# A change to a kernel

A Trainium2 kernel in Tile. Each change is traced through the code before it is run; then its result is given, and at the end why.

## The inputs

From the reference program:

~~~python
D_MODEL = 1024
BATCH = 1
SEQ = 512
DEPTH = 2
GRID_W = 64
CTX_LEN = 256
MIX_W = D_MODEL
FN_W = MIX_W // 4
FN_GROUPS = 4
FN_GD = FN_W // FN_GROUPS
NA_HD = 64
NA_W = 3 * MIX_W // 8
NA_HEADS = NA_W // NA_HD
NA_KH = 8
NA_KW = 16
GLA_HEADS = 4
GLA_V_W = MIX_W - FN_W - NA_W
GLA_DV = GLA_V_W // GLA_HEADS
GLA_QK_W = GLA_V_W // 2
GLA_DK = GLA_QK_W // GLA_HEADS
GLA_RANK = 16
GLA_GATE_NORM = 16.0
GLA_CHUNK = 64
ROPE_BASE = 10000.0
D_FF = ((8 * D_MODEL // 3 + 255) // 256) * 256
N_IN = FN_W + 3 * NA_W + 2 * GLA_QK_W + 2 * GLA_V_W + 2 * GLA_RANK
EPS = 1e-6
kernel_name = "hybrid_fnet_natten_gla_prefix_block"
F32 = jnp.float32
_drawn_inputs = setup_inputs
def setup_inputs(seed: int = 0) -> dict:
    key = jax.random.key(seed)
    ks = jax.random.split(key, 20)
    nrm = lambda k, shape, s: jax.random.normal(k, shape, F32) * s
    return {
        "x": nrm(ks[0], (BATCH, SEQ, D_MODEL), 1.0),
        "c": nrm(ks[1], (BATCH, D_MODEL), 1.0),
        "ctx": nrm(ks[2], (BATCH, CTX_LEN, D_MODEL), 1.0),
        "c_ctx": nrm(ks[3], (D_MODEL,), 1.0),
        "ada_w": nrm(ks[4], (DEPTH, D_MODEL, 6 * D_MODEL), 0.5 * D_MODEL ** -0.5),
        "ada_b": nrm(ks[5], (DEPTH, 6 * D_MODEL), 0.01),
        "norm_mix": 1.0 + nrm(ks[6], (DEPTH, D_MODEL), 0.02),
        "norm_ffn": 1.0 + nrm(ks[7], (DEPTH, D_MODEL), 0.02),
        "w_in": nrm(ks[8], (DEPTH, D_MODEL, N_IN), D_MODEL ** -0.5),
        "fnet_w": nrm(ks[9], (DEPTH, FN_W, FN_W), FN_W ** -0.5),
        "na_q_norm": 1.0 + nrm(ks[10], (DEPTH, NA_HD), 0.02),
        "na_k_norm": 1.0 + nrm(ks[11], (DEPTH, NA_HD), 0.02),
        "na_rpb": nrm(ks[12], (DEPTH, NA_HEADS, 2 * NA_KH - 1, 2 * NA_KW - 1), 0.1),
        "gla_alpha_w": nrm(ks[13], (DEPTH, 2, GLA_RANK, GLA_QK_W), GLA_RANK ** -0.5),
        "gla_alpha_b": nrm(ks[14], (DEPTH, 2, GLA_QK_W), 0.1),
        "gla_o_norm": 1.0 + nrm(ks[15], (DEPTH, GLA_DV), 0.02),
        "w_out": nrm(ks[16], (DEPTH, MIX_W, D_MODEL), MIX_W ** -0.5),
        "ffn_w1": nrm(ks[17], (DEPTH, D_MODEL, D_FF), D_MODEL ** -0.5),
        "ffn_w3": nrm(ks[18], (DEPTH, D_MODEL, D_FF), D_MODEL ** -0.5),
        "ffn_w2": nrm(ks[19], (DEPTH, D_FF, D_MODEL), D_FF ** -0.5),
    }
def setup_inputs(seed=0):
    import zlib
    import numpy as np
    out = dict(_drawn_inputs(seed))
    spreads = {}
    factors = {'ada_b': 3.68,
     'norm_mix': 7.434,
     'norm_ffn': 6.552,
     'na_q_norm': 8.0,
     'na_k_norm': 8.0,
     'na_rpb': 8.0,
     'gla_alpha_b': 7.155,
     'gla_o_norm': 8.0}
    for name, (base, spread) in spreads.items():
        noise = np.random.default_rng([zlib.crc32(name.encode()), seed]).standard_normal(out[name].shape)
        drawn = base * np.exp(spread * noise) if base else spread * noise
        out[name] = __import__('jax').numpy.asarray(drawn.astype(out[name].dtype))
    for name, factor in factors.items():
        out[name] = (out[name] * factor).astype(out[name].dtype)
    return out
~~~

## The kernel

This version passes the check below. Parts that the changes do not touch are left out, as marked.

~~~python
from contextlib import ExitStack
import numpy as np
import concourse.bacc as bacc
import concourse.bass as bass
import concourse.tile as tile
from concourse import mybir
from concourse.bass_utils import run_bass_kernel_spmd
F32 = mybir.dt.float32
F32R = mybir.dt.float32r
U32 = mybir.dt.uint32
AF = mybir.ActivationFunctionType
ALU = mybir.AluOpType
AX = mybir.AxisListType.X
PSUM = bass.MemoryType.PSUM
DM = 1024
KD = 8
TL, TC = 512, 256
DEPTH = 2
NFF = 22
EPS = 1e-6
NEG = -1e30
PACE = (((1,),(0,),(1,),(1,),(1,),(1,)),((0,),(1,),(1,),(0,)))
FF_PARTS = ((0, 8), (8, 15), (15, 22))
def _consts():
# ... lines 25 to 51 left out
    def dft(L):
        i = np.arange(L)
        th = 2 * np.pi * ((i[:, None] * i[None, :]) % L) / L
        return np.stack([np.cos(th), np.sin(th)]) / np.sqrt(L)
    c["dftc"] = dft(TC).reshape(2, 2, 128, TC).transpose(0, 2, 1, 3).astype(f)
    m = dft(TL)
    one = np.zeros((TL, 1))
# ... lines 59 to 78 left out
def _layout(inp):
    a = {k: np.asarray(v) for k, v in inp.items()}
    f = np.float32
    h = dict(_consts())
    kp = lambda w: w.reshape(KD, 128, -1).transpose(1, 0, 2)
    h["xt"] = kp(a["x"][0].T)
    h["cxt"] = kp(a["ctx"][0].T)
    h["cc"] = kp(np.stack([a["c"][0], a["c_ctx"]], 1))
    w = a["ada_w"].reshape(DEPTH, KD, 128, 3, 2048).transpose(0, 3, 1, 2, 4)
# ... lines 88 to 94 left out
    fx, nq, nk, nv, gq, gk, gv, gg, ga = np.split(w, pts[:-1], axis=2)
    tm = lambda z: z.reshape(DEPTH, 4, 2, 128, -1).transpose(0, 1, 3, 2, 4)
    h["wfx"] = tm(fx)
    h["wg0"] = tm(np.concatenate([gq, gk, ga], 2))
# ... lines 99 to 109 left out
    h["ogain"] = np.tile(a["gla_o_norm"], (1, 4)).reshape(DEPTH, 1, 384)
# ... lines 111 to 116 left out
    for i, (p, q) in enumerate(FF_PARTS):
        h[f"w2{i}"] = w[:, :, :, :, p:q]
    return {k: np.ascontiguousarray(v, dtype=f) for k, v in h.items()}
def hybrid_kernel(tc, d, out, dbg=None):
    nc = tc.nc
    ctx = ExitStack()
    V, S, G, T = nc.vector, nc.scalar, nc.gpsimd, nc.tensor
    def pool(stack, name, side=None, bufs=1, space=None):
        kw = {"space": space} if space is not None else {}
        if side:
            kw["side"] = side
        return stack.enter_context(tc.tile_pool(name=name, bufs=bufs, reuse_waits="tile", **kw))
    uid = [0]
    def mk(p, shape, dt=F32, tag=None, bufs=None):
        uid[0] += 1
        kw = {}
        if bufs:
            kw["bufs"] = bufs
        return p.tile(shape, dt, tag=tag or f"u{uid[0]}", name=f"{tag or 'u'}_{uid[0]}", **kw)
    def dump(name, ap):
        if dbg and name in dbg:
            nc.sync.dma_start(out=dbg[name], in_=ap)
    psp = pool(ctx, "psum", space=PSUM)
    PA = lambda: mk(psp, [128, 512], F32, "a", 3)
    PB = lambda: mk(psp, [128, 512], F32, "b", 2)
    PY = lambda: mk(psp, [128, 512], F32, "y", 1)
    PM = lambda: mk(psp, [128, 512], F32, "m", 2)
    turn = [0]
    def dense(kinds):
        turn[0] += 1
        return {"a": PA, "b": PB, "m": PM, "y": PY}[kinds[turn[0] % len(kinds)]]()
    def mm(o, l, r, start, stop):
        T.matmul(o, lhsT=l, rhs=r, start=start, stop=stop, skip_group_check=True)
    def mm3(o, lh, ll, rh, rl, start, stop):
        mm(o, lh, rh, start, False)
        mm(o, ll, rh, False, False)
        mm(o, lh, rl, False, stop)
    def tt(e, o, a, b, op):
        e.tensor_tensor(out=o, in0=a, in1=b, op=op)
    def stt(o, a, s, b, op0, op1):
        V.scalar_tensor_tensor(out=o, in0=a, scalar=s, in1=b, op0=op0, op1=op1)
    def act(o, i, f=AF.Identity, **kw):
        S.activation(out=o, in_=i, func=f, **kw)
    def split(src, h, l):
        act(h, src, AF.Copy)
        tt(V, l, src, h.bitcast(F32), ALU.subtract)
    cp = pool(ctx, "const", "left")
    def const(name, shape, dt=F32):
        t = mk(cp, shape, dt)
        nc.sync.dma_start(out=t, in_=d[name])
        return t
# ... lines 168 to 171 left out
    def open_x(name, ctx_too=True):
        st_ = ExitStack()
        xp = pool(st_, f"x{name}", "left")
        return st_, [mk(xp, [128, TL]) for _ in range(KD)], [mk(xp, [128, TC]) for _ in range(KD * ctx_too)]
    def load_x(xs, src):
        for k in range(KD):
            nc.sync.dma_start(out=xs[k], in_=src[:, k])
    xst, xl, xc = open_x("in")
    load_x(xl, d["xt"])
    c32 = mk(cp, [128, KD, 32])
    G.memset(c32, 0.0)
# ... lines 183 to 185 left out
    cu = mk(cp, [128, KD, 2])
    stt(cu, cth, 1.0, cin, ALU.add, ALU.mult)
    V.tensor_scalar(out=c32[:, :, 0:2], in0=cu, scalar1=0.5, scalar2=None, op0=ALU.mult)
    ident = const("ident", [128, 128])
    clock = [0]
    due = {}
    def later(lag, fn):
        due.setdefault(clock[0] + lag, []).append(fn)
    def tick():
        clock[0] += 1
        for fn in due.pop(clock[0], []):
            fn()
    def flush():
        while due:
            tick()
    modT = [mk(cp, [128, 2, 48]) for _ in range(DEPTH)]
    smod = [mk(cp, [128, 2, 2, KD]) for _ in range(DEPTH)]
    def ada_steps(l, qs, rawp, bufs, PS):
        chunks = [(q, k) for q in qs for k in range(KD)]
        def load(q, k):
            w = mk(rawp, [128, 4, 512], F32, "adaw", bufs)
            nc.sync.dma_start(out=w, in_=d["adaw"][3 * l + q - 1, k])
            return w
        nxt = load(*chunks[0])
        for n, (q, k) in enumerate(chunks):
            yield
# ... lines 212 to 214 left out
            for j in range(4):
                mm(ps[32 * j:32 * j + 32, :], c32[:, k, :], w[:, j, :], k == 0, k == KD - 1)
            if n + 1 < len(chunks):
                nxt = load(*chunks[n + 1])
            if k == KD - 1:
                ada_finish(l, q, ps, rawp, PS)
    def ada_finish(l, q, ps, rawp, PS):
        sb = mk(rawp, [128, 512], F32, "adas", 1)
        act(sb, ps, AF.Copy)
        tp = PS()
        for i in range(4):
            T.transpose(tp[:, 128 * i:128 * i + 128], sb[:, 128 * i:128 * i + 128], ident)
        v = tp.rearrange("p (i j s) -> p s i j", i=4, j=4)
        for s in range(2):
            tt(V, modT[l][:, s, 16 * q:16 * q + 16].rearrange("p (j i) -> p i j", i=4), v[:, s],
               adab[l][:, 16 * q:16 * q + 16].rearrange("p (j i) -> p i j", i=4), ALU.add)
            if q == 0:
                stt(smod[l][:, s, 0], modT[l][:, s, 8:16], 1.0, nmix[l], ALU.add, ALU.mult)
            if q == 2:
                stt(smod[l][:, s, 1], modT[l][:, s, 32:40], 1.0, nffn[l], ALU.add, ALU.mult)
    adab, nmix, nffn = [[mk(cp, [128, n]) for _ in range(DEPTH)] for n in (48, KD, KD)]
    def load_ada_consts(l):
        for lst, nm in ((adab, "adab"), (nmix, "nmix"), (nffn, "nffn")):
            nc.sync.dma_start(out=lst[l], in_=d[nm][l])
    drp = pool(ctx, "scratch", space=bass.MemoryType.DRAM)
    def ada_first(n, rawp, bufs):
        w = mk(rawp, [128, KD, 2, 128], F32, "adaw", bufs)
        nc.sync.dma_start(out=w, in_=d["ada0"][n])
        def products():
            ps = PA()
            for k in range(KD):
                for a in range(2):
                    g = 64 * a + 32 * (k % 2)
                    mm(ps[g:g + 32, 0:128], c32[:, k, :], w[:, k, a], k < 2, k >= KD - 2)
            sb = mk(rawp, [128, 128], F32, "adas", 2)
            act(sb, ps[:, 0:128], AF.Copy)
            return sb
        def finish(sb):
            tp = PA()
            T.transpose(tp[:, 0:128], sb, ident)
            v = tp[:, 0:128].rearrange("p (a r s) -> p s a r", a=2, r=2)
            red = mk(rawp, [128, 2, 2], F32, "adar", 2)
            V.tensor_reduce(out=red, in_=v[:, 0:2], op=ALU.add, axis=AX)
            tt(V, modT[0][:, :, n:16:8], red, adab[0][:, None, n:16:8].to_broadcast([128, 2, 2]), ALU.add)
            stt(smod[0][:, :, 0, n:n + 1], modT[0][:, :, 8 + n:9 + n], 1.0,
                nmix[0][:, None, n:n + 1].to_broadcast([128, 2, 1]), ALU.add, ALU.mult)
        return products, finish
    def norm_square(acc, xs, k, n, tp):
        if k == 0:
            act(acc, xs[0], AF.Square)
            return
        sq = mk(tp, [128, TL], F32, "nsq", 2)[:, :n]
        act(sq, xs[k], AF.Square)
        tt(G if n == TC else V, acc, acc, sq, ALU.add)
    def norm_acc(xs, n, tp):
        acc = mk(tp, [128, TL], F32, "nacc", 2)[:, :n]
        for k in range(KD):
            norm_square(acc, xs, k, n, tp)
        return acc, n
    def norm_stats(parts, tp):
        return norm_spread(norm_sums(parts, tp), tp)
    def norm_sums(parts, tp):
        acc, n = parts
        nt = n // 128
        sp = PA()
        for t in range(nt):
            mm(sp[:, t:t + 1], acc[:, 128 * t:128 * t + 128], ones[:, 0:1], t == 0, True)
        ms = mk(tp, [128, 4], F32, "nms", 2)
        V.tensor_scalar(out=ms[:, :nt], in0=sp[:, :nt], scalar1=1.0 / DM, scalar2=EPS, op0=ALU.mult, op1=ALU.add)
        rs = mk(tp, [128, 4], F32, "nrs", 2)
        tt(G, rs[:, :nt], ms[:, :nt], mhalf[:, :nt], ALU.pow)
        return rs, n
    def norm_spread(sums, tp):
        rs, n = sums
        rb = PA()
        for t in range(n // 128):
            dg = mk(tp, [128, 128], F32, "ndg", 4)
            V.tensor_scalar(out=dg, in0=ident, scalar1=rs[:, t:t + 1], scalar2=None, op0=ALU.mult)
            mm(rb[:, 128 * t:128 * t + 128], ones, dg, t == 0, True)
        return rb[:, :n]
    def norm_mod(items, tp):
        ts = [mk(tp, [128, TL], F32, "nt", 2)[:, :x.shape[-1]] for x, *_ in items]
        if items[0][4] is None:
            for t_, (x, sc, sh, h, _) in zip(ts, items):
                V.tensor_scalar(out=t_, in0=x, scalar1=sc, scalar2=sh, op0=ALU.mult, op1=ALU.add)
                split(t_, h[:, 0], h[:, 1])
            return
        for t_, (x, sc, sh, h, rb) in zip(ts, items):
            stt(t_, x, sc, rb, ALU.mult, ALU.mult)
            act(h[:, 0], t_, AF.Identity, bias=sh)
        for t_, (x, sc, sh, h, rb) in zip(ts, items):
            stt(h[:, 1], t_, sh, h[:, 0].bitcast(F32), ALU.add, ALU.subtract)
    def wraw(p, src, n, rb, cap):
        r = mk(p, [128, cap], F32, "raw", rb)[:, :n]
        nc.sync.dma_start(out=r, in_=src)
        return r
    def wsplit(p, r, shape, hb, cap, tag="whl"):
        n = int(np.prod(shape))
        hl = mk(p, [128, 2, cap], F32R, tag, hb)
        hh, ll = hl[:, 0, :n], hl[:, 1, :n]
        split(r, hh, ll)
        pat = {2: "p (a b) -> p a b", 3: "p (a b c) -> p a b c"}[len(shape)]
        kw = dict(zip("abc", shape))
        return hh.rearrange(pat, **kw), ll.rearrange(pat, **kw)
    def wload(p, src, shape, rb=2, hb=2, cap=None, tag="whl"):
        n = int(np.prod(shape))
        cap = cap or n
        return wsplit(p, wraw(p, src, n, rb, cap), shape, hb, cap, tag)
    def lconst(nm, l, shape):
        t = mk(cp, shape, F32, "l_" + nm, 1)
        src = d[nm][l]
        nc.sync.dma_start(out=t, in_=src.to_broadcast(shape) if nm == "ogain" else src)
        return t
    early = 0
    for l in range(DEPTH):
        last = l == DEPTH - 1
        ctx_q = not last
        tiles = [0, 1, 2, 3, 4, 5]
        qtiles = tiles if ctx_q else tiles[2:]
        scr = {n: mk(drp, [TL + TC, 384], F32, f"scr_{n}{l}") for n in "kvqg"}
        p1 = ExitStack()
        wp = pool(p1, f"w{l}", "right")
        hp = pool(p1, f"h{l}", "right")
        hc = [mk(hp, [128, 2, TC], F32R) for _ in range(KD)]
        hl = [mk(hp, [128, 2, TL], F32R) for _ in range(KD)]
        nst_ = ExitStack()
        np0 = pool(nst_, f"n{l}", "left")
        def item(xs, hs, s, rb, k):
            return xs[k], smod[l][:, s, 0, k:k + 1], modT[l][:, s, k:k + 1], hs[k], rb
        def modulate(xs, hs, s, rb):
            for k in range(KD):
                norm_mod([item(xs, hs, s, rb, k)], np0)
        def ht(k, part, i):
            if i < 2:
                return hc[k][:, part, 128 * i:128 * i + 128]
            return hl[k][:, part, 128 * i - 256:128 * i - 128]
        def wgroup(src, cols):
            return [wload(wp, src[i], (2, cols), 2, 5, 832) for i in range(4)]
        def token_major(ps, w, i, c0, k):
            wh, wl = w[k // 2]
            mm3(ps, ht(k, 0, i), ht(k, 1, i), wh[:, k % 2, c0:], wl[:, k % 2, c0:], k == 0, k == KD - 1)
        def first_projection():
            ada, raws, w, sb = [], [], [], {}
            def load(n):
                for _ in range(n):
                    if len(ada) == 3:
                        load_x(xc, d["cxt"])
                    ada.append(ada_first(len(ada), np0, 6))
                    if len(ada) == 1:
                        load_ada_consts(0)
                    if len(ada) % 2:
                        raws.append(wraw(wp, d["wg"][l, 0, len(raws)], 768, 2, 832))
            w_split = lambda: w.append(wsplit(wp, raws[len(w)], (2, 384), 5, 832))
            load(4)
            sums = norm_sums(norm_acc(xl, TL, np0), np0)
            sb[0] = ada[0][0]()
            rb, rbc = mk(np0, [128, TL], F32, "rb", 1), mk(np0, [128, TC], F32, "rbc", 1)
            ada[0][1](sb[0])
            spread = norm_spread(sums, np0)
            act(rb, spread, AF.Copy)
            ps = {i: p()[:, :384] for i, p in zip((2, 3, 4, 5, 0, 1), (PM, PM, PY, PB, PB, PA))}
            products = lambda tiles, ks: [token_major(ps[i], w, i, 0, k) for k in ks for i in tiles]
            accc = mk(np0, [128, TL], F32, "nacc", 2)[:, :TC]
            squared, modded, ready = 0, 0, []
            squares, mods = {2: 3, 3: 3, 4: 2}, {7: 4, 8: 4}
            for n in range(KD + 1):
                if 0 < n < KD:
                    ada[n][1](sb[n])
                if n + 1 < KD:
                    sb[n + 1] = ada[n + 1][0]()
                if n:
                    products((2, 3, 4, 5), (n - 1,))
                items = [item(xl, hl, 0, rb, n)] if n < KD else []
                new = list(range(modded, modded + mods.get(n, 0)))
                modded += len(new)
                items += [item(xc, hc, 1, rbc, k) for k in new]
                norm_mod(items[:1], np0)
                if n == 6:
                    spread = norm_spread(sumc, np0)
                if n % 2 == 0 and n < KD:
                    w_split()
                for z in range(1, len(items), 2):
                    norm_mod(items[z:z + 2], np0)
                for _ in range(squares.get(n, 0)):
                    norm_square(accc, xc, squared, TC, np0)
                    squared += 1
                if n == 5:
                    sumc = norm_sums((accc, TC), np0)
                products((0, 1), ready)
                ready = new
                if n == 6:
                    act(rbc, spread, AF.Copy)
                load(1 if len(ada) < KD else 0)
            products((0, 1), ready)
            return w, ps
        if l == 0:
            with tc.manual_schedule():
                w_first, ps_first = first_projection()
            load_ada_consts(1)
            tri = const("tri", [128, 4, 128])
            msk = const("msk", [128, 2, 128])
            ind = const("ind", [128, 2])
            rope = const("rope", [128, 4, 2, 48])
            d64 = const("d64", [128, 2, 128])
        else:
            with tc.high_priority(tc.cur_priority - early):
                rc_ = norm_stats(norm_acc(xc, TC, np0), np0)
            accl = norm_acc(xl, TL, np0)
            modulate(xc, hc, 1, rc_)
            w_first, ps_first = wgroup(d["wg"][l, 0], 384), {}
            for i in range(2):
                ps_first[i] = dense("mbmby")[:, :384]
                for k in range(KD):
                    token_major(ps_first[i], w_first, i, 0, k)
                accl = norm_spread(accl, np0) if i else norm_sums(accl, np0)
            modulate(xl, hl, 0, accl)
        nst_.close()
        xst.close()
        alpha = lconst("alpha", l, [33, 384])
        nag = lconst("nag", l, [128, 2])
        qg = mk(cp, [128, 1], F32, "qg", 1)
        stt(qg, nag[:, 0:1], 0.125, nag[:, 1:2], ALU.mult, ALU.mult)
        ogb = lconst("ogain", l, [128, 384])
        fnw = lconst("fnw", l, [128, 2, 256])
        tp = pool(p1, f"t{l}", "right")
        zst, gst, s1 = ExitStack(), ExitStack(), ExitStack()
        zp = pool(zst, f"z{l}", "left")
        gp = pool(gst, f"gla{l}", "left")
        s1p = pool(s1, f"gs{l}", "left")
        steps = ada_steps(0, (1, 2), s1p, 1, PA) if l == 0 else iter(())
        def group(src, cols, specs, evac, together=0, w=None, ps=None):
            w = w or wgroup(src, cols)
            ps = ps or {}
            for n, (i, c0) in enumerate(specs):
                if n == len(specs) - together:
                    for m, (j, cj) in enumerate(specs[n:]):
                        ps[j] = dense("mbmbya")[:, :cols - cj]
                    for k in range(KD):
                        for j, cj in specs[n:]:
                            token_major(ps[j], w, j, cj, k)
                if i not in ps:
                    ps[i] = dense("mbmby")[:, :cols - c0]
                    for k in range(KD):
                        token_major(ps[i], w, i, c0, k)
                tick()
                evac(i, ps[i])
                if i % 2:
                    next(steps, None)
        gqk = {}
        gv = {i: mk(gp, [128, 384], F32, f"gv{i}") for i in tiles}
        aT = mk(s1p, [33, 768])
        V.memset(aT[32:33, :], 1.0)
        def ev_qk(i, ps):
            gqk[i] = mk(gp, [128, 8, 48], F32, "gqk", 3)
            ga = mk(tp, [128, 32], F32, "ga", 3)
            if i >= 2:
                raw = mk(tp, [128, 8, 48], F32, "raw_qk", 1)
                act(raw.rearrange("p a b -> p (a b)"), ps[:, :384], AF.Copy)
                act(ga, ps[:, 384:416], AF.Copy)
                t = i - 2
                t1 = mk(tp, [128, 8, 48], F32, "rp1", 1)
                t2 = mk(tp, [128, 8, 48], F32, "rp2", 1)
                cb = rope[:, t, 0][:, None, :].to_broadcast([128, 8, 48])
                tt(G, t1, raw, cb, ALU.mult)
                r4 = raw.rearrange("p a (h u w) -> p a h u w", h=2, u=2)
                o4 = t2.rearrange("p a (h u w) -> p a h u w", h=2, u=2)
                s4 = rope[:, t, 1].rearrange("p (h u w) -> p h u w", h=2, u=2)
                for u in range(2):
                    tt(G, o4[:, :, :, u], r4[:, :, :, 1 - u],
                       s4[:, None, :, u].to_broadcast([128, 8, 2, 12]), ALU.mult)
                tt(G, gqk[i], t1, t2, ALU.add)
            else:
                c0 = 0 if ctx_q else 192
                act(gqk[i].rearrange("p a b -> p (a b)")[:, c0:], ps[:, 0:384 - c0], AF.Copy)
                act(ga, ps[:, 384 - c0:416 - c0], AF.Copy)
            def gate_T():
                tps = PA()
                T.transpose(tps[:32, 0:128], ga, ident)
                act(aT[0:32, 128 * i:128 * i + 128], tps[:32, 0:128], AF.Copy)
            later(1, gate_T)
            later(2, lambda: gate(i))
            later(4, lambda: decays(i))
            later(6, lambda: kvstate(i))
        both = [(i, 0) for i in tiles]
        qonly = [(i, 0) for i in qtiles]
        npad = 2
# ... lines 501 to 503 left out
        kin = {i: mk(gp, [128, 8, 64]) for i in qtiles}
        for t in kend + glp + list(qin.values()) + list(kin.values()):
            G.memset(t[:, :, 48:64], 0.0)
        st = {c: mk(gp, [128, 4, 96]) for c in range(12)}
        dec = mk(gp, [128, 6, 4, 2])
        v3 = lambda a: a.rearrange("p (a b) -> p a b", b=48)
        v4 = lambda a: a.rearrange("p (s a b) -> p s a b", s=2, a=4)
        p4 = lambda a: a[:, :, 0:48].rearrange("p (s a) b -> p s a b", s=2)
        def gate(i):
            zps = PA()[:, :384]
            mm(zps, aT[:, 128 * i:128 * i + 128], alpha, True, True)
            ab = mk(s1p, [128, 384], F32, "ab", 1)
            act(ab, zps, AF.Abs)
            act(ab, ab, AF.Exp, scale=-1.0)
            act(ab, ab, AF.Ln, bias=1.0)
            stt(glp[i % npad][:, :, 0:48], v3(zps), 0.0, v3(ab), ALU.min, ALU.subtract)
        def decays(i):
# ... lines 521 to 531 left out
            kb = gqk[i][:, 4:8][:, None].to_broadcast([128, 2, 4, 48])
            tt(V, p4(ke), kb, v4(ee), ALU.mult)
            if i in qtiles:
                bi = PA()[:, :384]
# ... lines 536 to 541 left out
                qb = gqk[i][:, 0:4][:, None].to_broadcast([128, 2, 4, 48])
                tt(V, p4(qin[i]), qb, v4(eb), ALU.mult)
                tt(V, p4(kin[i]), kb, v4(en), ALU.mult)
        def kvstate(i):
            ke = kend[i % npad]
            for ch in range(2):
                rows = slice(64 * ch, 64 * ch + 64)
                kv = PA()[:, :384]
                for dp in range(4):
                    for hh in range(2):
                        h = 2 * (dp % 2) + hh
                        mm(kv[64 * hh:64 * hh + 64, 96 * dp:96 * dp + 96], ke[rows, 2 * dp + hh],
                           gv[i][rows, 96 * h:96 * h + 96], dp == 0, True)
                act(st[2 * i + ch].rearrange("p a b -> p (a b)"), kv, AF.Copy)
        group(d["wg"][l, 0], 384, both if l else both[2:] + both[:2], lambda i, ps: act(gv[i], ps, AF.Copy),
              4 * l, w_first, ps_first)
        group(d["wg0"][l], 416, [(i, 0 if i in qtiles else 192) for i in tiles], ev_qk)
        order = [list(range(12)), [3, 2, 1, 0] + list(range(11, 3, -1))]
        prev = [{order[dr][n]: order[dr][n - 1] for n in range(1, 12)} for dr in range(2)]
        def headnorm(dst, ps):
            sq = mk(tp, [128, 384], F32, "hsq", 1)
            act(sq, ps, AF.Square)
            ss = mk(tp, [128, 6], F32, "hss", 2)
            V.tensor_reduce(out=ss, in_=sq.rearrange("p (h e) -> p h e", h=6), op=ALU.add, axis=AX)
            V.tensor_scalar(out=ss, in0=ss, scalar1=1.0 / 64, scalar2=EPS, op0=ALU.mult, op1=ALU.add)
            rs = mk(tp, [128, 6], F32, "hrs", 2)
            tt(G, rs, ss, mhalf[:, :6], ALU.pow)
            tt(V, dst.rearrange("p (h e) -> p h e", h=6), ps.rearrange("p (h e) -> p h e", h=6),
               rs[:, :, None].to_broadcast([128, 6, 64]), ALU.mult)
        def ev_scr(nm):
            def ev(i, ps):
                dst = mk(tp, [128, 384], F32, "nst", 2)
                if nm in "kq":
                    headnorm(dst, ps)
                elif nm == "v":
                    act(dst, ps, AF.Copy)
                else:
                    th = mk(tp, [128, 384], F32, "gth", 1)
                    act(th, ps, AF.Tanh, scale=0.5)
                    stt(th, th, 1.0, ps, ALU.add, ALU.mult)
                    tt(G, dst, th, ogb, ALU.mult)
                nc.sync.dma_start(out=scr[nm][128 * i:128 * i + 128], in_=dst)
            return ev
# ... lines 585 to 588 left out
        for n in range(1, 12):
            for dr in range(2):
                c, pr = order[dr][n], order[dr][n - 1]
                for pa in range(2):
                    dp = 2 * dr + pa
                    stt(st[c][:, dp], st[pr][:, dp], dec[:, c // 2, dp, c % 2:c % 2 + 1], st[c][:, dp],
                        ALU.mult, ALU.add)
        ze = [mk(zp, [128, 2, 258], F32R) for _ in range(2)]
        zo = [mk(zp, [128, 2, 256], F32R) for _ in range(2)]
        zc = [mk(zp, [128, 2, TC], F32R) for _ in range(2)] if ctx_q else None
        w = wgroup(d["wfx"][l], 256)
        for m in range(2):
            sl = slice(128 * m, 128 * m + 128)
            for (hs, n) in ((hc, TC), (hl, TL)):
                if hs is hc and not ctx_q:
                    continue
                ps = dense("mbmby")[:, :n]
# ... lines 606 to 608 left out
                tick()
                if hs is hc:
                    split(ps, zc[m][:, 0], zc[m][:, 1])
                    continue
                zf = mk(wp, [128, 832], F32, "raw", 2)[:, :TL]
                act(zf, ps, AF.Copy)
                fold = mk(wp, [128, 832], F32, "raw", 2)
                fe, fo = fold[:, 0:258], fold[:, 258:514]
                G.memset(fo[:, 0:1], 0.0)
                act(fe[:, 0:257:256], ps[:, 0:257:256], AF.Copy)
                tt(V, fe[:, 1:256], zf[:, 1:256], zf[:, 511:256:-1], ALU.add)
                tt(V, fo[:, 1:256], zf[:, 1:256], zf[:, 511:256:-1], ALU.subtract)
                split(fe[:, 0:257], ze[m][:, 0, 0:257], ze[m][:, 1, 0:257])
                split(fo, zo[m][:, 0], zo[m][:, 1])
        for _ in steps:
# ... lines 624 to 630 left out
        ygl = mk(yp, [128, 2, 3, TL], F32R)
        ygc = mk(yp, [128, 2, 3, TC], F32R) if ctx_q else None
        yfl = [mk(yp, [128, 2, TL], F32R) for _ in range(2)]
        yfc = [mk(yp, [128, 2, TC], F32R) for _ in range(2)] if ctx_q else None
        nap = pool(yst, f"nq{l}", "right")
        kn, vn, qn = {}, {}, {}
        def load_heads(p, nm, dst):
            grid = scr[nm][TC:].rearrange("(r c) f -> r c f", r=8)
            for j in range(6):
                if nm == "q" and j >= 4 and not ctx_q:
# ... lines 641 to 651 left out
        def features_of_heads(p, pr):
# ... lines 653 to 655 left out
            for src, dst, gain in ((kn, kt, None), (qn, qt, qg)):
                for (j0, nj) in ((0, 4), (4, 2)):
                    if src is qn and j0 and not ctx_q:
                        continue
                    sl = slice(128 * j0, 128 * (j0 + nj))
                    ps = PB()[:, :128 * nj]
                    for j in range(nj):
                        T.transpose(ps[:, 128 * j:128 * j + 128], src[j0 + j][:, cols], ident)
                    if gain is None:
                        split(ps, dst[:, 0, sl], dst[:, 1, sl])
                    else:
                        act(dst[:, 0, sl], ps, AF.Copy, scale=gain)
                        stt(dst[:, 1, sl], ps, gain, dst[:, 0, sl].bitcast(F32), ALU.mult, ALU.subtract)
            return qt, kt
# ... lines 670 to 677 left out
        NB = 2
        def out_tile(n, i):
# ... lines 680 to 683 left out
            for src, dst, sc in ((kin[i], kT, 1.0), (qin[i], qT, 48.0 ** -0.5)):
                ps = PB()
                for dp in range(4):
                    T.transpose(ps[:, 128 * dp:128 * dp + 128], src[:, 2 * dp:2 * dp + 2].rearrange("p a b -> p (a b)"),
                                ident)
                act(dst.rearrange("p a b -> p (a b)"), ps, AF.Copy, scale=sc)
            asum = mk(s2p, [128, 2, 2, 128], F32, "asum", NB)
            def scores_():
                am = [attm[n % 2], attb[n % 2]]
                for hh in range(2):
                    r = slice(64 * hh, 64 * hh + 64)
                    at = PA()
                    for dp in range(4):
                        mm(at[:, 128 * dp:128 * dp + 128], kT[r, dp], qT[r, dp], dp == 0, True)
                    for dr in range(2):
                        V.copy_predicated(am[dr][:, hh], msk[:, dr].bitcast(U32)[:, None].to_broadcast([128, 2, 128]),
                                          at[:, 256 * dr:256 * dr + 256].rearrange("p (a b) -> p a b", a=2))
                tt(G, asum, am[0], am[1], ALU.add)
            def outputs():
                sq = mk(s2p, [128, 384], F32, "osq", 1)
                oo = []
                for hh in range(2):
# ... lines 706 to 711 left out
                    for dr in range(2):
                        for pa in range(2):
                            dp = 2 * dr + pa
                            for ch in range(2):
                                c = 2 * i + ch
                                if c in prev[dr]:
                                    mm(o[64 * ch:64 * ch + 64, 96 * pa:96 * pa + 96],
                                       qT[r, dp, 64 * ch:64 * ch + 64], st[prev[dr][c]][r, dp], False, dr == 1)
                    act(sq[:, 192 * hh:192 * hh + 192], o, AF.Square)
                ss = mk(s2p, [128, 4], F32, "oss", 2)
                V.tensor_reduce(out=ss, in_=sq.rearrange("p (h e) -> p h e", h=4), op=ALU.add, axis=AX)
                V.tensor_scalar(out=ss, in0=ss, scalar1=4.0 / 96, scalar2=4.0 * EPS, op0=ALU.mult, op1=ALU.add)
                rs = mk(s2p, [128, 4], F32, "ors", 2)
                tt(G, rs, ss, mhalf[:, :4], ALU.pow)
                y = mk(s2p, [128, 384], F32, "oy", 2)
                for hh in range(2):
# ... lines 728 to 731 left out
                def to_features():
                    yt = PB()
                    for m in range(3):
                        T.transpose(yt[:, 128 * m:128 * m + 128], y[:, 128 * m:128 * m + 128], ident)
                    dst, t = (ygc, i) if i < 2 else (ygl, i - 2)
                    sl = slice(128 * t, 128 * t + 128)
                    split(yt[:, 0:384].rearrange("p (a b) -> p a b", a=3), dst[:, 0, :, sl], dst[:, 1, :, sl])
# ... lines 739 to 741 left out
        def fourier():
# ... lines 743 to 750 left out
            def features(t, parts, rows):
                ps = PY()
                for c, z in parts:
                    for k in range(2):
                        mm3(ps[:rows, 256 * c:256 * c + 256], z[k][:, 0, 128 * t:128 * t + rows],
                            z[k][:, 1, 128 * t:128 * t + rows], mw[:, 0, k, 256 * c:256 * c + 256],
                            mw[:, 1, k, 256 * c:256 * c + 256], k == 0 and c == 0, k == 1)
                n = 256 * len(parts)
                a = mk(fp, [128, 2, n], F32R, f"ab{n}", n // 256)
                split(ps[:rows, :n], a[:rows, 0, :n], a[:rows, 1, :n])
                return a
            if ctx_q:
                for t in range(2):
                    abt.append(features(t, ((0, zc), (1, zc)), 128))
                    yield
                ps = [PM()[:, :TC] for _ in range(2)]
                for c in range(2):
                    dh, dl = wload(fp, d["dftc"][c], (2, TC), 1, 2)
                    for t in range(2):
                        for m in range(2):
# ... lines 771 to 787 left out
            for m in range(2):
# ... lines 789 to 796 left out
                pe = mk(fp, [128, 258], F32, "pe", 1)
                act(pe[:, 0:256], ps[:, 0:256], AF.Copy)
                yy = mk(fp, [128, TL + 2], F32, "raw", 1)[:, :TL]
                act(yy[:, 0:257:256], ps[:, 0:257:256], AF.Copy)
                tt(V, yy[:, 1:256], pe[:, 1:256], ps[:, 257:512], ALU.add)
                tt(V, yy[:, 511:256:-1], pe[:, 1:256], ps[:, 257:512], ALU.subtract)
                split(yy, yfl[m][:, 0], yfl[m][:, 1])
                yield
# ... lines 805 to 816 left out
        def load_bias(p, h):
            bias[h] = bi = mk(p, [128, 3, 256], F32, "bias", 2)
            nc.sync.dma_start(out=bi[:, 0:2], in_=d["rpb"][l, h])
            G.memset(bi[:, 2], 0.0)
        for h in range(2):
            load_bias(nap, h)
        for _ in fn:
# ... lines 824 to 830 left out
        ynl = [mk(ynp, [128, 2, TL], F32R) for _ in range(3)]
        ync = [mk(ynp, [128, 2, TC], F32R) for _ in range(3)] if ctx_q else None
        wop = pool(yst, f"wo{l}", "right")
        xst, xl, xc = open_x(l, ctx_q)
        nst = ExitStack()
        np_ = pool(nst, f"na{l}", "left")
        load_heads(np_, "v", vn)
        if ctx_q:
            load_x(xc, d["cxt"])
        load_x(xl, xsrc if l else d["xt"])
        gm = lambda s, k: modT[l][:, s, 16 + k:17 + k]
        def wout(src, nk, streams, kinds, whole=False):
            nb, cap = (KD, 128 * nk) if whole else (2, 640)
            tag = "whl" + "w" * whole
            load = lambda m: wload(wop, src[m], (nk, 128), 2, nb, cap, tag)
            w = [load(m) for m in range(KD if whole else 1)]
            def product(m, ys, xs, s):
                wh, wl = w[m]
                ps = dense(kinds)[:, :xs[m].shape[-1]]
                for j in range(nk):
                    mm3(ps, wh[:, j], wl[:, j], ys[j][:, 0], ys[j][:, 1], j == 0, j == nk - 1)
                stt(xs[m], ps, gm(s, m), xs[m], ALU.mult, ALU.add)
            if whole:
                for n, st_ in enumerate(streams):
# ... lines 855 to 858 left out
            for m in range(KD):
                if m < KD - 1:
                    w.append(load(m + 1))
                for n, st_ in enumerate(streams):
                    product(m, *st_)
                    yield n == 0
        ya = lambda g, f: [g[:, :, j] for j in range(3)] + f
        both_x = lambda yc, yl: ([(yc, xc, 1)] if ctx_q else []) + [(yl, xl, 0)]
        wo = wout(d["woa"][l], 5, both_x(ya(ygc, yfc) if ctx_q else None, ya(ygl, yfl)), "m")
        for pr in range(3):
# ... lines 869 to 872 left out
            BI = {h: bias[h] for h in hds}
            qt, kt_ = first_heads[pr] if pr in first_heads else features_of_heads(np_ if pr % 2 else nap, pr)
            def scores(o, hh, q0, k, start, stop, qt=qt, kt_=kt_):
                r = slice(64 * hh, 64 * hh + 64)
                mm3(o, qt[r, 0, q0:q0 + 128], qt[r, 1, q0:q0 + 128], k(kt_[r, 0]), k(kt_[r, 1]), start, stop)
            def probs_T(p):
                ps = PB()
                for j in range(4):
                    T.transpose(ps[:, 128 * j:128 * j + 128], p[:, 128 * j:128 * j + 128], ident)
                pT = mk(np_, [128, 4, 128], F32, "pT", 3)
                turn[0] += 1
                if turn[0] % 2:
                    act(pT.rearrange("p a b -> p (a b)"), ps, AF.Copy)
                else:
                    V.tensor_copy(pT.rearrange("p a b -> p (a b)"), ps)
                return pT
            yl_ = [None]
            def local(b, pr=pr, hds=hds, BI=BI, scores=scores, yl_=yl_):
                P = {}
                for h in hds:
                    sp = PA()
                    if b < 3:
                        loc = lambda k: k[:, 128 * b:128 * b + 256]
                    else:
                        loc = lambda k: k[:, 0:512].rearrange("p (a b) -> p a b", a=4)[:, 0::3]
                    scores(sp[:, 0:256], h % 2, 128 * b, loc, True, True)
                    scores(sp[:, 256:512], h % 2, 128 * b, lambda k: k[:, 512:768], False, True)
                    mx = mk(np_, [128, 1], F32, "mx", 4)
                    s = mk(np_, [128, 512], F32, "s", 2)
                    v = 0 if b < 3 else 1
                    V.tensor_tensor_reduce(out=s.rearrange("p (a b) -> p a b", a=2),
                                           in0=sp.rearrange("p (a b) -> p a b", a=2),
                                           in1=BI[h][:, v::2 - v][:, 0:2], op0=ALU.add, op1=ALU.max,
                                           scale=1.0, scalar=-3e38, accum_out=mx)
                    nm = mk(np_, [128, 1], F32, "nm", 4)
# ... lines 908 to 914 left out
                def values():
# ... lines 916 to 918 left out
                    PT = {h: probs_T(P[h]) for h in hds}
# ... lines 920 to 929 left out
                    lo = ynl[pr][:, 1].rearrange("p (r c) -> p r c", r=8)
                    mid = lambda a: a[:, :, 8:56].rearrange("p r (b c) -> p r b c", b=3)
                    split(src, mid(hi), mid(lo))
                    src = yps[:, 384:512].rearrange("p (g r c) -> p g r c", g=2, r=8)
                    edge = lambda a: a.rearrange("p r (g c) -> p g r c", g=8)[:, 0::7]
                    split(src, edge(hi), edge(lo))
                later(1, values)
            def context(pr=pr, hds=hds, scores=scores):
                P = {}
                for h in hds:
                    sp = PA()
                    for t in range(2):
                        scores(sp[:, 256 * t:256 * t + 256], h % 2, 512 + 128 * t, lambda k: k[:, 512:768], t == 0, True)
                    s3 = sp.rearrange("p (a b) -> p a b", a=2)
                    nm = mk(np_, [128, 2], F32, "nmx", 4)
# ... lines 945 to 955 left out
                def values():
                    yps = PY()
                    for h in hds:
                        pT = probs_T(P[h])
                        hh = h % 2
                        for kt in range(2):
                            mm(yps[64 * hh:64 * hh + 64, 0:256], vn[4 + kt][:, 64 * h:64 * h + 64], pT[:, kt::2],
                               kt == 0, kt == 1)
                    split(yps[:, 0:256], ync[pr][:, 0], ync[pr][:, 1])
# ... lines 965 to 974 left out
        for _ in wo:
            pass
        half = lambda ts, h: [t[..., 256 * h:256 * h + 256] for t in ts]
        streams = both_x(ync, ynl) if ctx_q else [(half(ynl, h), half(xl, h), 0) for h in range(2)]
        for n, first in enumerate(wout(d["wob"][l], 3, streams, "mbmya", not ctx_q)):
            if n == 2:
# ... lines 981 to 986 left out
        tp = pool(p4_, f"ft{l}", "right")
        gpool = pool(p4_, f"fg{l}", "right")
        wp = pool(p4_, f"fw{l}", "right")
        hl = [mk(hp, [128, 2, TL], F32R) for _ in range(KD)]
        hc = [mk(hp, [128, 2, TC], F32R) for _ in range(KD)] if ctx_q else None
        nst_ = ExitStack()
        np0 = pool(nst_, f"fn{l}", "left")
        def modulate(xs, hs, s, rb):
            for k in range(KD):
                norm_mod([(xs[k], smod[l][:, s, 1, k:k + 1], modT[l][:, s, 24 + k:25 + k], hs[k], rb)], np0)
        def fload(src, n):
            return wload(wp, src, (n, 128), 3, (6 if last else 5), 1024)
        def w13(u):
            return [fload(d["w13"][l, u, :, wi], KD) for wi in range(2)]
        if ctx_q:
            first, second = (TC, xc, hc, 1, slice(0, TC)), (TL, xl, hl, 0, slice(0, TL))
        else:
            first, second = [(256, half(xl, h), half(hl, h), 0, slice(256 * h, 256 * h + 256)) for h in range(2)]
        with tc.high_priority(tc.cur_priority - early_w):
            W_first = [w13(u) for u in range(2)]
        with tc.high_priority(tc.cur_priority - early):
            rb = norm_stats(norm_acc(first[1], first[0], np0), np0)
        modulate(*first[1:4], rb)
        acc = norm_acc(second[1], second[0], np0)
# ... lines 1011 to 1015 left out
        ALL = "abmaybma"
        def up_psum(n):
            if n == TL:
                return dense(ALL), dense(ALL)
            bank = dense(ALL)
            return bank[:, :n], bank[:, n:2 * n]
        def up_k(n, ps, w, wi, hs, k):
            wh, wl = w[wi]
            mm3(ps[wi], wh[:, k], wl[:, k], hs[k][:, 0], hs[k][:, 1],
                k == 0 and (wi == 0 or n == TL), k == KD - 1)
        def gate_up(ps, g):
            n = g.shape[-1]
            t_ = mk(tp, [128, n], F32, f"ft{n}", 2)
            act(t_, ps[0], AF.Tanh, scale=0.5)
            stt(t_, t_, 1.0, ps[0], ALU.add, ALU.mult)
            stt(t_, t_, 0.5, ps[1], ALU.mult, ALU.mult)
            split(t_, g[:, 0], g[:, 1])
        def gated(n):
            gs[n].append(mk(gpool, [128, 2, n], F32R, f"g{n}", 16 if last else 8))
            return gs[n][-1]
        for pi, (f0, f1) in enumerate(FF_PARTS):
            gs = {n: [] for n, _, _, _ in streams}
            for f in range(f0, f1, 1 if pi else 2):
                pair = [f] if pi else [f, f + 1]
                W = W_first if f == 0 else [w13(u) for u in pair]
                if f == 0:
                    gt = {s: [gated(n) for _ in pair] for n, _, _, s in streams}
                    for n, xs, hs, s, sl in (first, second):
                        PS = [up_psum(n) for _ in pair]
# ... lines 1045 to 1075 left out
            for mc in range(4):
                W = [fload(d[f"w2{pi}"][l, mc, :, mi], nf) for mi in range(2)]
# ... lines 1078 to 1090 left out
        for _ in steps:
# ... lines 1092 to 1096 left out
_OUT = (128, KD, TL)
def kernel(**inputs):
    arrays = _layout(inputs)
    nc = bacc.Bacc("TRN2", target_bir_lowering=False, num_devices=1)
    d = {n: nc.dram_tensor(f"in_{n}", a.shape, F32, kind="ExternalInput").ap() for n, a in arrays.items()}
    out = nc.dram_tensor("out_t", _OUT, F32, kind="ExternalOutput").ap()
    with tile.TileContext(nc) as tc:
        hybrid_kernel(tc, d, out)
    r = run_bass_kernel_spmd(nc, [{f"in_{n}": a for n, a in arrays.items()}], core_ids=[0])
    o = r.results[0]["out_t"]
    return np.ascontiguousarray(o.transpose(2, 1, 0).reshape(1, TL, DM))
~~~

## The check

Each version is built for the chip and then run in the instruction-level simulator with its race detector on. The run must end, and the outputs must be finite and agree with the reference within bounds. A version can fail by a data race, a semaphore race, a deadlock, NaN or inf, wrong values, a read of memory that it has not written, or a refusal by the build. The simulator fills memory that was never written with NaN and refuses most reads of bytes that still belong to an earlier tile. Tile gives a tile its slot at its first write; tiles of one tag take their slots in the order in which the code first writes them, while other ready work may be reordered; a deadlock over slots is found when the kernel is built.

## Change 1, to the kernel above

~~~diff
--- before.py
+++ after.py
@@ -259,17 +259,14 @@
             stt(smod[0][:, :, 0, n:n + 1], modT[0][:, :, 8 + n:9 + n], 1.0,
                 nmix[0][:, None, n:n + 1].to_broadcast([128, 2, 1]), ALU.add, ALU.mult)
         return products, finish
-    def norm_square(acc, xs, k, n, tp):
-        if k == 0:
+    def norm_acc(xs, n, tp, part=(1, KD), acc=None):
+        if acc is None:
+            acc = mk(tp, [128, TL], F32, "nacc", 2)[:, :n]
             act(acc, xs[0], AF.Square)
-            return
-        sq = mk(tp, [128, TL], F32, "nsq", 2)[:, :n]
-        act(sq, xs[k], AF.Square)
-        tt(G if n == TC else V, acc, acc, sq, ALU.add)
-    def norm_acc(xs, n, tp):
-        acc = mk(tp, [128, TL], F32, "nacc", 2)[:, :n]
-        for k in range(KD):
-            norm_square(acc, xs, k, n, tp)
+        for k in range(*part):
+            sq = mk(tp, [128, TL], F32, "nsq", 2)[:, :n]
+            act(sq, xs[k], AF.Square)
+            tt(V if n == TL or part != (1, KD) else G, acc, acc, sq, ALU.add)
         return acc, n
     def norm_stats(parts, tp):
         return norm_spread(norm_sums(parts, tp), tp)
@@ -357,55 +354,43 @@
             ada, raws, w, sb = [], [], [], {}
             def load(n):
                 for _ in range(n):
-                    if len(ada) == 3:
-                        load_x(xc, d["cxt"])
                     ada.append(ada_first(len(ada), np0, 6))
                     if len(ada) == 1:
                         load_ada_consts(0)
                     if len(ada) % 2:
                         raws.append(wraw(wp, d["wg"][l, 0, len(raws)], 768, 2, 832))
             w_split = lambda: w.append(wsplit(wp, raws[len(w)], (2, 384), 5, 832))
-            load(4)
+            load(1)
+            load_x(xc, d["cxt"])
+            load(3)
             sums = norm_sums(norm_acc(xl, TL, np0), np0)
             sb[0] = ada[0][0]()
+            cacc = norm_acc(xc, TC, np0, (1, 5))
             rb, rbc = mk(np0, [128, TL], F32, "rb", 1), mk(np0, [128, TC], F32, "rbc", 1)
+            act(rb, norm_spread(sums, np0), AF.Copy)
+            norm_acc(xc, TC, np0, (5, KD), cacc[0])
             ada[0][1](sb[0])
-            spread = norm_spread(sums, np0)
-            act(rb, spread, AF.Copy)
+            sums = norm_sums(cacc, np0)
             ps = {i: p()[:, :384] for i, p in zip((2, 3, 4, 5, 0, 1), (PM, PM, PY, PB, PB, PA))}
-            products = lambda tiles, ks: [token_major(ps[i], w, i, 0, k) for k in ks for i in tiles]
-            accc = mk(np0, [128, TL], F32, "nacc", 2)[:, :TC]
-            squared, modded, ready = 0, 0, []
-            squares, mods = {2: 3, 3: 3, 4: 2}, {7: 4, 8: 4}
-            for n in range(KD + 1):
-                if 0 < n < KD:
+            sb[1] = ada[1][0]()
+            norm_mod([item(xl, hl, 0, rb, 0)], np0)
+            w_split()
+            for n in range(1, KD + 1):
+                if n < KD:
                     ada[n][1](sb[n])
+                if n == 1:
+                    act(rbc, norm_spread(sums, np0), AF.Copy)
                 if n + 1 < KD:
                     sb[n + 1] = ada[n + 1][0]()
-                if n:
-                    products((2, 3, 4, 5), (n - 1,))
                 items = [item(xl, hl, 0, rb, n)] if n < KD else []
-                new = list(range(modded, modded + mods.get(n, 0)))
-                modded += len(new)
-                items += [item(xc, hc, 1, rbc, k) for k in new]
-                norm_mod(items[:1], np0)
-                if n == 6:
-                    spread = norm_spread(sumc, np0)
+                norm_mod(items + ([item(xc, hc, 1, rbc, n)] if 1 < n < KD else []), np0) if items else None
+                if n == 1:
+                    norm_mod([item(xc, hc, 1, rbc, 0), item(xc, hc, 1, rbc, 1)], np0)
+                for i in (2, 3, 4, 5, 0, 1):
+                    token_major(ps[i], w, i, 0, n - 1)
                 if n % 2 == 0 and n < KD:
                     w_split()
-                for z in range(1, len(items), 2):
-                    norm_mod(items[z:z + 2], np0)
-                for _ in range(squares.get(n, 0)):
-                    norm_square(accc, xc, squared, TC, np0)
-                    squared += 1
-                if n == 5:
-                    sumc = norm_sums((accc, TC), np0)
-                products((0, 1), ready)
-                ready = new
-                if n == 6:
-                    act(rbc, spread, AF.Copy)
                 load(1 if len(ada) < KD else 0)
-            products((0, 1), ready)
             return w, ps
         if l == 0:
             with tc.manual_schedule():
~~~

### Trace

1. Hunks in order.
- `norm_square` is removed. `norm_acc` gains `part=(1, KD)` and `acc=None`. It touches tags "nacc" (2) and "nsq" (2), and chooses V or G for the add.
- In `first_projection`, `load_x(xc, ...)` moves from the fourth ada load to just after the first. `load(4)` becomes `load(1)` plus `load(3)`.
- The context squares move ahead of the loop, as `norm_acc(xc, TC, np0, (1, 5))` and `norm_acc(xc, TC, np0, (5, KD), cacc[0])`. The context `norm_sums` also moves ahead of the loop, and its `norm_spread` goes to n = 1.
- Trip 0 of the loop is peeled: `sb[1]`, `norm_mod` for `hl[0]`, and the first `w_split()`. The loop then runs n = 1..8.
- Context modulation goes two items at n = 1, then one per trip. The products cover tiles (2, 3, 4, 5, 0, 1) for `k = n - 1` together.
- The `squares`, `mods` and `ready` bookkeeping goes.

2. `norm_acc`, default call. `acc` is None, so a "nacc" tile is made and `act(acc, xs[0], AF.Square)` is its first write. The loop `range(1, 8)` then adds seven squares. The old loop did k = 0 as the square and k = 1..7 as adds, so the result is identical. Engine choice: for n = 512, V as before; for n = 256 with part (1, 8), `n == TL` is false and `part != (1, KD)` is false, so G as before. The layer-1 and FFN callers therefore keep their behaviour.

3. `norm_acc` in two parts. The first call has part (1, 5): square of xc[0], then k = 1, 2, 3, 4. It returns `(acc, 256)`. The second call passes `cacc[0]`, so no new tile is made and no square overwrites it; k = 5, 6, 7 are added. All eight chunks are counted once. Both calls use V, and the add has two SBUF inputs of full 128-partition tiles, which start in the same quadrant; the Trainium skill's VectorE hang condition needs different quadrants. The second call's return is dropped, but the add is in place and `norm_sums(cacc, np0)` follows it.

4. Is any removed name still used? `norm_square` was called by `norm_acc` and `first_projection` in the printed lines. Both are rewritten. Unprinted lines cannot be checked; none of the named partial functions is a norm helper. `accc`, `sumc`, `spread`, `ready`, `modded` and the `products` lambda no longer appear in the new body either.

5. Loading order. `load(1)` emits ada 0, then `load_ada_consts(0)` because `len(ada) == 1`, then raw 0. Eight xc DMAs follow. `load(3)` emits ada 1, ada 2 with raw 1, and ada 3. xc is written before the first `act(acc, xs[0], AF.Square)` on it, so its readers depend on these DMAs.

6. "adaw" has 6 buffers. Four loads come before the loop; trips 1, 2, 3 and 4 load ada 4, 5, 6 and 7. Trip n calls `ada[n + 1][0]()`: trip 1 needs ada 2, trip 2 ada 3, trip 3 ada 4 (list index present since trip 1), trip 6 ada 7 (present since trip 4). No index error arises. The seventh load (trip 3) reuses the slot of ada 0, whose matmuls were issued before the loop; the eighth (trip 4) reuses that of ada 1, also done before the loop.

7. "raw" has 2 buffers. Raws are loaded at ada counts 1, 3, 5 and 7: two before the loop, raw 2 at the end of trip 1, raw 3 at the end of trip 3. Raw 2 needs raw 0 released: `w_split()` before the loop reads it. Raw 3 needs raw 1 released: the `w_split()` of trip 2 reads it. Later splits come at n = 4 (raw 2) and n = 6 (raw 3). In each case the releasing reader is earlier in code than the reload, so the written order contains no wait on a later instruction. Four splits in all fit the 5 "whl" buffers.

8. Are the weights ready for the products? `token_major(ps[i], w, i, 0, n - 1)` uses `w[(n - 1) // 2]`. Trips 1 and 2 use w[0]; trip 3 uses w[1], appended at the end of trip 2; trip 5 uses w[2], appended in trip 4; trip 7 uses w[3], appended in trip 6. Trip 8 uses w[3]. All exist.

9. Is every `hc[k]` and `hl[k]` written before it is read? hl[0] is made before the loop, and hl[n] in trip n for n = 1..7. hc[0] and hc[1] come from the `if n == 1:` block, before that trip's products; hc[n] in trip n for n = 2..7. Trip 1 reads index 0, trip 4 reads index 3 (made in trip 3), trip 8 reads index 7 (made in trip 7). At n = 8 `items` is empty and the conditional expression skips `norm_mod`, so `items[0]` is not touched.

10. Scale and shift. `item` reads column k of `smod[0]` and `modT[0]` for its stream. `finish` writes column n for both streams. `ada[0][1](sb[0])` precedes the `norm_mod` of hl[0], and `ada[n][1](sb[n])` opens each trip n < 8 before that trip's `norm_mod`. hc[0] and hc[1] at trip 1 need columns 0 and 1, both done. `rb` is filled by `act(rb, norm_spread(sums, np0), AF.Copy)` before hl[0]; `rbc` is filled at n == 1 before hc[0].

11. `sums` is rebound. The first value is consumed by the `rb` spread before `sums = norm_sums(cacc, np0)`. The second has n = 256, so the spread view is `rb[:, :256]` and matches `rbc` of [128, TC]. "nms" and "nrs" have 2 buffers each and only two uses here.

12. "nt" with 2 buffers. A mixed pair makes a 512-wide and a 256-wide slice; each `stt` uses operands of one width. Two tiles at most are live per call, and both are last read by the final `stt` loop of that call. At trip 1 the pair after the single item reuses slots whose readers came earlier. "adas" (2): sb[n] is transposed in `finish` before sb[n + 1] is written.

13. PSUM tag "a", 3 slots. Now `ps[1]` takes its slot in trip 1 instead of near the end, and keeps it to the evacuation. Two slots remain. In trip 2 the users are `tp` (read by the reduce), then the ada product bank (read by `act`). The trip-1 spread is read at once by `act(rbc, ...)`. Each transient bank is read before the next PA is written, so even one free slot suffices. Tags m, y and b hold 2 + 1 + 2 banks for the other five tiles and nothing else here takes them.

14. Accumulation flags. Each of the six product tiles owns its own bank; `k == 0` starts it in trip 1 and `k == KD - 1` stops it in trip 8. The Trainium skill says that a start clears the written bits of its bank in the quadrants written, so interleaving six banks with other banks' starts harms no partial sum. Each tile gets k = 0..7 exactly once.

15. Space and return. No tag of `np0` or `wp` grows, and no new tag appears. `group` receives the same four weights and six banks, evacuated in order 2, 3, 4, 5, 0, 1; the `act(gv[i], ps, AF.Copy)` reads follow the last products.

16. Weighing. No fault was met. The riskiest new access is the trip-1 product on tiles 0 and 1, which reads hc[0] through the early `rbc`; it closes with `norm_mod([item(xc, hc, 1, rbc, 0), item(xc, hc, 1, rbc, 1)], np0)` placed before the products. The early hold of a PA slot is next, and closes by the immediate reads of the transient banks. The forecast is that the version will pass.

Verdict before the run: it passes the check (chance of passing: 94 in 100).

### Result

The version passed the check.

## Why change 1 passed

A near version read memory that it had not written, or went out of bounds:

~~~text
RuntimeError: Attempt to read data for sbuf tensor rbc_74_213 (id: 73) accessed memory that's uninitialized
~~~

From that version to this one (the hunks that bear on the fault; 2 others are left out):

~~~diff
--- before.py
+++ after.py
@@ -366,46 +361,35 @@
                         raws.append(wraw(wp, d["wg"][l, 0, len(raws)], 768, 2, 832))
             w_split = lambda: w.append(wsplit(wp, raws[len(w)], (2, 384), 5, 832))
-            load(4)
+            load(1)
+            load_x(xc, d["cxt"])
+            load(3)
             sums = norm_sums(norm_acc(xl, TL, np0), np0)
             sb[0] = ada[0][0]()
+            cacc = norm_acc(xc, TC, np0, (1, 5))
             rb, rbc = mk(np0, [128, TL], F32, "rb", 1), mk(np0, [128, TC], F32, "rbc", 1)
-            spread = norm_spread(sums, np0)
-            act(rb, spread, AF.Copy)
+            act(rb, norm_spread(sums, np0), AF.Copy)
+            norm_acc(xc, TC, np0, (5, KD), cacc[0])
             ada[0][1](sb[0])
+            sums = norm_sums(cacc, np0)
             ps = {i: p()[:, :384] for i, p in zip((2, 3, 4, 5, 0, 1), (PM, PM, PY, PB, PB, PA))}
-            products = lambda tiles, ks: [token_major(ps[i], w, i, 0, k) for k in ks for i in tiles]
-            accc = mk(np0, [128, TL], F32, "nacc", 2)[:, :TC]
-            squared, modded, ready = 0, 0, []
-            squares, mods = {3: 2, 4: 3, 5: 3}, {6: 1, 7: 3, 8: 4}
-            for n in range(KD + 1):
-                if 0 < n < KD:
+            sb[1] = ada[1][0]()
+            norm_mod([item(xl, hl, 0, rb, 0)], np0)
+            w_split()
+            for n in range(1, KD + 1):
+                if n < KD:
                     ada[n][1](sb[n])
+                if n == 1:
+                    act(rbc, norm_spread(sums, np0), AF.Copy)
                 if n + 1 < KD:
                     sb[n + 1] = ada[n + 1][0]()
-                if n:
-                    products((2, 3, 4, 5), (n - 1,))
                 items = [item(xl, hl, 0, rb, n)] if n < KD else []
-                new = list(range(modded, modded + mods.get(n, 0)))
-                modded += len(new)
-                items += [item(xc, hc, 1, rbc, k) for k in new]
-                if items:
-                    norm_mod(items[:1], np0)
-                if n == 6:
-                    spread = norm_spread(sumc, np0)
+                norm_mod(items + ([item(xc, hc, 1, rbc, n)] if 1 < n < KD else []), np0) if items else None
+                if n == 1:
+                    norm_mod([item(xc, hc, 1, rbc, 0), item(xc, hc, 1, rbc, 1)], np0)
+                for i in (2, 3, 4, 5, 0, 1):
+                    token_major(ps[i], w, i, 0, n - 1)
                 if n % 2 == 0 and n < KD:
                     w_split()
-                for z in range(1, len(items), 2):
-                    norm_mod(items[z:z + 2], np0)
-                for _ in range(squares.get(n, 0)):
-                    norm_square(accc, xc, squared, TC, np0)
-                    squared += 1
-                if n == 5:
-                    sumc = norm_sums((accc, TC), np0)
-                products((0, 1), ready)
-                ready = new
-                if n == 6:
-                    act(rbc, spread, AF.Copy)
                 load(1 if len(ada) < KD else 0)
-            products((0, 1), ready)
             return w, ps
         if l == 0:
~~~

The place that could most easily break is `rbc`. `first_projection` runs under `tc.manual_schedule()`, and every context `norm_mod` reads `rbc` as its multiplier. Its only write must come first.

Here `sums = norm_sums(cacc, np0)` stands before the loop. Trip 1 runs `act(rbc, norm_spread(sums, np0), AF.Copy)` before `norm_mod([item(xc, hc, 1, rbc, 0), item(xc, hc, 1, rbc, 1)], np0)`. The single context items begin at n = 2, by `1 < n < KD`. The statistics are complete by then: parts (1, 5) and (5, KD) add chunks 1 to 7 to the square of chunk 0.

The near version shows what this order prevents. Its `mods` is `{6: 1, 7: 3, 8: 4}`, so at n = 6 `items` holds context chunk 0. `norm_mod(items[z:z + 2], np0)` reads `rbc` in that trip, while `act(rbc, spread, AF.Copy)` comes later, near the trip's end. The message names `rbc_74_213` as uninitialized, which fits that read.

The passing kernel has the same late `act`, but `{7: 4, 8: 4}` puts the first context item at n = 7. The deciding rule, no read before the first write, comes from the check and the message.

The trace in hindsight. The forecast was right. Step 10 decided it: "`rbc` is filled at n == 1 before hc[0]", the very order the near version lacks. Steps 9 and 11 complete it, with hc[0] and hc[1] made before the trip-1 products and the context `sums` formed before the loop. The recount agrees: eight ada loads, raws at counts 1, 3, 5 and 7, four splits in five buffers, six product banks with one of the three "a" slots held. The pass settles the doubt over the early hold of that slot in the simulator. Step 4 left the unprinted lines unchecked for other uses of `norm_square`; the pass shows none was met. A chip was not run.

To carry over. When work is moved between trips of a hand-ordered software pipeline, find the one write of each shared intermediate, such as `rbc`, and compare its place with the first reader in the same trip, since a table entry that starts one trip earlier can put the read first.
